# Final output projection (the seven-product join and its eight-token tail): operand preparation on ScalarE and the matmuls on TensorE

A Trainium2 kernel in raw Bass, reviewed for correctness before it was run.

## The reference

~~~python
import jax, jax.numpy as jnp
from jax import lax
import numpy as np
D_MODEL = 1024
BATCH = 1
SEQ = 2048
DEPTH = 1
DEC_BATCH = 8
DEC_SEQ = 1
PAST_LEN = 2048
PAGE_SIZE = 128
N_HEADS = 8
QK_NOPE = 128
QK_ROPE = 64
V_DIM = 128
Q_RANK = 256
KV_RANK = 128
ATT_WIDTH = N_HEADS * V_DIM
SOFTMAX_SCALE = (QK_NOPE + QK_ROPE) ** -0.5
ROPE_BASE = 10000.0
Q_BLOCK = 128
NEG_INF = -1e30
POOL_WINDOWS = (2, 4, 8, 16)
N_POOL_GROUPS = 4
POOL_GROUP_DIM = 128
POOL_WIDTH = N_POOL_GROUPS * POOL_GROUP_DIM
POOL_HIST = 15
EPS = 1e-6
OFF_KV = Q_RANK
OFF_KR = OFF_KV + KV_RANK
OFF_ZA = OFF_KR + QK_ROPE
OFF_UP = OFF_ZA + ATT_WIDTH
OFF_ZP = OFF_UP + POOL_WIDTH
OFF_GA = OFF_ZP + POOL_WIDTH
OFF_GP = OFF_GA + D_MODEL
IN_COLS = OFF_GP + D_MODEL
SPLIT_POINTS = (OFF_KV, OFF_KR, OFF_ZA, OFF_UP, OFF_ZP, OFF_GA, OFF_GP)
kernel_name = "mla_pool_gated_hybrid_step"
def rmsnorm(x, g):
    xf = x.astype(jnp.float32)
    y = xf * lax.rsqrt(jnp.mean(xf * xf, axis=-1, keepdims=True) + EPS)
    return (y * g.astype(jnp.float32)).astype(x.dtype)
def rope(x, pos):
    half = QK_ROPE // 2
    inv = ROPE_BASE ** (-jnp.arange(half, dtype=jnp.float32) / half)
    ang = pos.astype(jnp.float32)[:, None] * inv[None, :]
    shape = (1, pos.shape[0]) + (1,) * (x.ndim - 3) + (half,)
    cos = jnp.cos(ang).reshape(shape)
    sin = jnp.sin(ang).reshape(shape)
    xf = x.astype(jnp.float32)
    x1, x2 = xf[..., :half], xf[..., half:]
    return jnp.concatenate([x1 * cos - x2 * sin, x2 * cos + x1 * sin], axis=-1).astype(x.dtype)
def mla_attend(q_abs, q_r, q_pos, ckv, kr, k_pos):
    s = (jnp.einsum('bqhr,bkr->bhqk', q_abs, ckv).astype(jnp.float32)
         + jnp.einsum('bqhp,bkp->bhqk', q_r, kr).astype(jnp.float32)) * SOFTMAX_SCALE
    mask = q_pos[:, None] >= k_pos[None, :]
    s = jnp.where(mask[None, None], s, NEG_INF)
    p = jax.nn.softmax(s, axis=-1).astype(ckv.dtype)
    return jnp.einsum('bhqk,bkr->bqhr', p, ckv)
def blocked_causal_mla(q_abs, q_r, pos, ckv, kr):
    b, L = q_abs.shape[0], q_abs.shape[1]
    nb = L // Q_BLOCK
    qa_b = q_abs.reshape(b, nb, Q_BLOCK, N_HEADS, KV_RANK).swapaxes(0, 1)
    qr_b = q_r.reshape(b, nb, Q_BLOCK, N_HEADS, QK_ROPE).swapaxes(0, 1)
    qp_b = pos.reshape(nb, Q_BLOCK)
    def one_block(args):
        qa, qr, qp = args
        return mla_attend(qa, qr, qp, ckv, kr, pos)
    o = lax.map(one_block, (qa_b, qr_b, qp_b))
    return o.swapaxes(0, 1).reshape(b, L, N_HEADS, KV_RANK)
def pool_mixer(u, hist, pos, w_pool, pool_scale):
    L = u.shape[1]
    u_ext = jnp.concatenate([hist, u], axis=1)
    cs = jnp.cumsum(u_ext.astype(jnp.float32), axis=1)
    cs = jnp.pad(cs, ((0, 0), (1, 0), (0, 0)))
    end = cs[:, POOL_HIST + 1:POOL_HIST + 1 + L]
    groups = []
    for g, w in enumerate(POOL_WINDOWS):
        lo, hi = g * POOL_GROUP_DIM, (g + 1) * POOL_GROUP_DIM
        start = cs[:, POOL_HIST + 1 - w:POOL_HIST + 1 - w + L, lo:hi]
        cnt = jnp.minimum(w, pos + 1).astype(jnp.float32)[None, :, None]
        groups.append((end[..., lo:hi] - start) / cnt)
    pooled = jnp.concatenate(groups, axis=-1) - u.astype(jnp.float32)
    pooled = pooled.astype(u.dtype).reshape(u.shape[0], L, N_POOL_GROUPS, POOL_GROUP_DIM)
    mixed = jnp.einsum('bsgc,gcd->bsgd', pooled, w_pool).reshape(u.shape[0], L, POOL_WIDTH)
    return mixed * pool_scale, u_ext[:, -POOL_HIST:]
def mixer_layer(x, pos0, pool_hist, past_ckv, past_kr,
                g_pre, w_in, g_q, w_uq, g_kv, w_uk, w_uv, w_o_att,
                w_pool, pool_scale, w_o_pool, w_out):
    b, L, _ = x.shape
    h = rmsnorm(x, g_pre)
    z = h @ w_in
    q_lat, kv_lat, k_r, z_att, u_pool, z_pool, g_att, g_pool = jnp.split(z, SPLIT_POINTS, axis=-1)
    pos = pos0 + jnp.arange(L, dtype=jnp.int32)
    q = (rmsnorm(q_lat, g_q) @ w_uq).reshape(b, L, N_HEADS, QK_NOPE + QK_ROPE)
    q_nope = q[..., :QK_NOPE]
    q_r = rope(q[..., QK_NOPE:], pos)
    q_abs = jnp.einsum('bshn,rhn->bshr', q_nope, w_uk)
    ckv_new = rmsnorm(kv_lat, g_kv)
    kr_new = rope(k_r, pos)
    if past_ckv is None:
        o_lat = blocked_causal_mla(q_abs, q_r, pos, ckv_new, kr_new)
    else:
        ckv_all = jnp.concatenate([past_ckv, ckv_new], axis=1)
        kr_all = jnp.concatenate([past_kr, kr_new], axis=1)
        k_pos = jnp.arange(ckv_all.shape[1], dtype=jnp.int32)
        o_lat = mla_attend(q_abs, q_r, pos, ckv_all, kr_all, k_pos)
    o = jnp.einsum('bshr,rhv->bshv', o_lat, w_uv).reshape(b, L, ATT_WIDTH)
    y_att = (o * jax.nn.silu(z_att)) @ w_o_att
    p, pool_state = pool_mixer(u_pool, pool_hist, pos, w_pool, pool_scale)
    y_pool = (p * jax.nn.silu(z_pool)) @ w_o_pool
    merged = jax.nn.sigmoid(g_att) * y_att + jax.nn.sigmoid(g_pool) * y_pool
    x = x + merged @ w_out
    return x, ckv_new, kr_new, pool_state
def setup_inputs(seed: int = 0) -> dict:
    key = jax.random.key(seed)
    ks = jax.random.split(key, 24)
    n_pages = PAST_LEN // PAGE_SIZE
    n_used = DEC_BATCH * n_pages
    n_phys = n_used + n_used // 4
    def nrm(k, shape, scale):
        return jax.random.normal(k, shape, dtype=jnp.float32) * scale
    def gain(k, shape):
        return 1.0 + 0.05 * jax.random.normal(k, shape, dtype=jnp.float32)
    page_table = jax.random.permutation(ks[0], n_phys)[:n_used].reshape(DEC_BATCH, n_pages).astype(jnp.int32)
    return {
        "x_prompt": nrm(ks[1], (BATCH, SEQ, D_MODEL), 1.0),
        "x_sample": nrm(ks[2], (DEC_BATCH, DEC_SEQ, D_MODEL), 1.0),
        "cache_ckv": nrm(ks[3], (DEPTH, n_phys, PAGE_SIZE, KV_RANK), 1.0),
        "cache_krope": nrm(ks[4], (DEPTH, n_phys, PAGE_SIZE, QK_ROPE), 1.0),
        "state_pool": nrm(ks[5], (DEPTH, DEC_BATCH, POOL_HIST, POOL_WIDTH), 1.0),
        "page_table": page_table,
        "g_pre": gain(ks[6], (DEPTH, D_MODEL)),
        "w_in": nrm(ks[7], (DEPTH, D_MODEL, IN_COLS), D_MODEL ** -0.5),
        "g_q": gain(ks[8], (DEPTH, Q_RANK)),
        "w_uq": nrm(ks[9], (DEPTH, Q_RANK, N_HEADS * (QK_NOPE + QK_ROPE)), Q_RANK ** -0.5),
        "g_kv": gain(ks[10], (DEPTH, KV_RANK)),
        "w_uk": nrm(ks[11], (DEPTH, KV_RANK, N_HEADS, QK_NOPE), KV_RANK ** -0.5),
        "w_uv": nrm(ks[12], (DEPTH, KV_RANK, N_HEADS, V_DIM), KV_RANK ** -0.5),
        "w_o_att": nrm(ks[13], (DEPTH, ATT_WIDTH, D_MODEL), ATT_WIDTH ** -0.5),
        "w_pool": nrm(ks[14], (DEPTH, N_POOL_GROUPS, POOL_GROUP_DIM, POOL_GROUP_DIM), POOL_GROUP_DIM ** -0.5),
        "pool_scale": gain(ks[15], (DEPTH, POOL_WIDTH)),
        "w_o_pool": nrm(ks[16], (DEPTH, POOL_WIDTH, D_MODEL), POOL_WIDTH ** -0.5),
        "w_out": nrm(ks[17], (DEPTH, D_MODEL, D_MODEL), D_MODEL ** -0.5),
        "g_final": gain(ks[18], (D_MODEL,)),
    }
def reference(x_prompt, x_sample, cache_ckv, cache_krope, state_pool, page_table,
              g_pre, w_in, g_q, w_uq, g_kv, w_uk, w_uv, w_o_att,
              w_pool, pool_scale, w_o_pool, w_out, g_final):
    dec_b = x_sample.shape[0]
    past_len = page_table.shape[1] * cache_ckv.shape[2]
    xp, xs = x_prompt, x_sample
    ckv_p, kr_p, pool_p, ckv_s, kr_s, pool_s = [], [], [], [], [], []
    for l in range(DEPTH):
        lw = (g_pre[l], w_in[l], g_q[l], w_uq[l], g_kv[l], w_uk[l], w_uv[l], w_o_att[l],
              w_pool[l], pool_scale[l], w_o_pool[l], w_out[l])
        hist0 = jnp.zeros((xp.shape[0], POOL_HIST, POOL_WIDTH), dtype=xp.dtype)
        xp, c_p, k_p, s_p = mixer_layer(xp, 0, hist0, None, None, *lw)
        past_ckv = cache_ckv[l][page_table].reshape(dec_b, past_len, KV_RANK)
        past_kr = cache_krope[l][page_table].reshape(dec_b, past_len, QK_ROPE)
        xs, c_s, k_s, s_s = mixer_layer(xs, past_len, state_pool[l], past_ckv, past_kr, *lw)
        ckv_p.append(c_p); kr_p.append(k_p); pool_p.append(s_p)
        ckv_s.append(c_s); kr_s.append(k_s); pool_s.append(s_s)
    y_prompt = rmsnorm(xp, g_final)
    y_sample = rmsnorm(xs, g_final)
    return (y_prompt, y_sample, jnp.stack(ckv_p), jnp.stack(kr_p), jnp.stack(pool_p),
            jnp.stack(ckv_s), jnp.stack(kr_s), jnp.stack(pool_s))
_drawn_inputs = setup_inputs
def setup_inputs(seed=0):
    import zlib
    import numpy as np
    out = dict(_drawn_inputs(seed))
    spreads = {}
    factors = {'cache_ckv': 5.279, 'cache_krope': 8.0, 'g_q': 8.0, 'pool_scale': 4.223}
    for name, (base, spread) in spreads.items():
        noise = np.random.default_rng([zlib.crc32(name.encode()), seed]).standard_normal(out[name].shape)
        drawn = base * np.exp(spread * noise) if base else spread * noise
        out[name] = __import__('jax').numpy.asarray(drawn.astype(out[name].dtype))
    for name, factor in factors.items():
        out[name] = (out[name] * factor).astype(out[name].dtype)
    return out
~~~

## The kernel before

This version passed the check below.

Parts that the change does not touch are left out, as marked.

~~~python
import math
from contextlib import ExitStack
import numpy as np
import concourse.bass as bass
from concourse import mybir
f32 = mybir.dt.float32
f32r = mybir.dt.float32r
i32 = mybir.dt.int32
ALU = mybir.AluOpType
ACT = mybir.ActivationFunctionType
AX = mybir.AxisListType
P = 128
D = 1024
KD = D // P
SEQ = 2048
NDEC = 8
NH = 8
NOPE = 128
ROPE = 64
R = 128
QR = 256
KQ = QR // P
PAST = 2048
PAGE = 128
NPAGES = PAST // PAGE
NPHYS = NDEC * NPAGES + NDEC * NPAGES // 4
NG = 4
HIST = 15
WINDOWS = (2, 4, 8, 16)
EPS = 1e-6
SCALE = float((NOPE + ROPE) ** -0.5)
NEG = -1e30
PT = SEQ // P
NT = PT + 1
ROWS = NT * P
LAT = QR + R + ROPE
ABS = NH * R
QROPE = NH * ROPE
QCOLS = QROPE + ABS
NS, NTB, NPT = 3, 3, 4
PART = 8
SMALL = 8
FIRST_TILES = (2, 0, 3, 1)
RUN = PAST // P
QUAD = 4
PAD = P // QUAD
EARLY_N, EARLY_R = 4, 3
ROWS_N, ROWS_R = 3, 2
HG = 4
NGRP = NH // HG
T = 412
NC = -(-(SEQ + NDEC) // T)
TOK = NC * T
NSUB = -(-T // P)
BLOCKS = tuple(min(P, T - s * P) for s in range(NSUB))
WHOLE = T // P
REST = T - WHOLE * P
TAIL = 23
HD = KD // 2
NAP, HA = 4, 258
TA = 2 * HA
TOKA = NAP * TA
LAST = SEQ - (NAP - 1) * TA
PAIRS = 2 * NG + KD
UNIT = HD * P
FIRST_SUMS = SMALL + 2
# ... lines 67 to 86 left out
def after(e, *waits):
    for sem, value in waits:
        wait(e, sem, value)
def three_products(pe, out, stationary, moving, depth, first=True, last=True, again=False):
    for k in range(depth):
        for a, b in ((0, 0), (0, 1), (1, 0)):
# ... lines 93 to 96 left out
TILES = (NT - 1,) + tuple(range(PT))
WIDTHS = (NDEC,) + PT * (P,)
GROUPS_Q = ((0, 1, 2),) + tuple((n, n + 1) for n in range(3, NT, 2))
GROUP_OF = {n: k for k, members in enumerate(GROUPS_Q) for n in members}
OFFSET = {n: sum(WIDTHS[a] for a in members if a < n) for members in GROUPS_Q for n in members}
NQ = tuple(sum(WIDTHS[n] for n in members) for members in GROUPS_Q)
WIDE_Q = max(NQ)
NARROW = 32
RING = 4
# ... lines 106 to 135 left out
def project(nc, io, keep, block):
    with ExitStack() as ctx:
        def sb(name, shape, dt=f32):
            return ctx.enter_context(nc.sbuf_tensor("a_" + name, shape, dt))
        def sem(name):
            return ctx.enter_context(nc.semaphore("a_" + name))
# ... lines 142 to 186 left out
        FIRST, CONSTS = 16 * 3, 16 * 5
# ... lines 188 to 208 left out
        LAST_STEP, ABSORB_STEP, PIECES = NT + 3, 2, KD // 2
# ... lines 210 to 279 left out
        def _(pool):
# ... lines 281 to 328 left out
            for u in range(READY):
                query_low(pool, keep, u)
            pool.wait_ge(q_ok, len(parts))
            pool.wait_ge(keep["q_ok"], READY)
        @block.scalar
# ... lines 334 to 411 left out
        def _(dve):
# ... lines 413 to 444 left out
            for i in range(1, LAST_STEP + 1):
# ... lines 446 to 460 left out
                def rotation():
                    for k, a in halves(i):
# ... lines 463 to 473 left out
                        else:
                            for n, bank in enumerate(part.banks):
                                dve.tensor_tensor(qcos[:, n, 0:width], ps_q[bank][:, 0:width], turn[:, k % 2, 0, 0:width],
                                                  ALU.mult)
                                last = dve.tensor_tensor(qsin[:, n, 0:width], ps_q[bank][:, 0:width],
                                                         turn[:, k % 2, 1, 0:width], ALU.mult)
                            last.then_inc(qcos_ok, 1)
                        dve.wait_ge(qcos_ok, part.count)
                        wait(dve, q_out[a], stores(k))
# ... lines 483 to 501 left out
                if i == ABSORB_STEP:
                    dve.wait_ge(wq_hi, PIECES + 5)
                    split(dve, wq[:, 1, :, 0:QROPE], wq_f[:, :, :], wq[:, 0, :, 0:QROPE]).then_inc(weights_ok, 1)
            dve.wait_ge(q_ok, len(parts))
            dve.wait_ge(kr_ok, NT)
            dve.wait_ge(qout_d, sum(part.heads is None for part in parts))
# ... lines 508 to 577 left out
QUERY = 5 * 16
READY = 2
# ... lines 580 to 737 left out
def attend(nc, io, keep, early, block):
    with ExitStack() as ctx:
        def sb(name, shape, dt=f32):
            return ctx.enter_context(nc.sbuf_tensor("b_" + name, shape, dt))
        def sem(name):
            return ctx.enter_context(nc.semaphore("b_" + name))
# ... lines 744 to 849 left out
        def _(pool):
# ... lines 851 to 853 left out
            def add_quarters(n):
# ... lines 855 to 857 left out
                of, to = quarters[n % 2], sums[n % 2]
                pool.tensor_tensor(to[:, 0, :], of[:, 2, :], of[:, 3, :], ALU.add).then_inc(added, 1)
                pool.tensor_tensor(to[:, 2, :], of[:, 0, :], of[:, 2, :], ALU.subtract).then_inc(added, 1)
                pool.wait_ge(added, 4 * n + 1)
                pool.tensor_tensor(to[:, 1, :], to[:, 0, :], of[:, 0, :], ALU.subtract).then_inc(added, 1)
                pool.wait_ge(added, 4 * n + 3)
                pool.tensor_tensor(to[:, 3, :], of[:, 1, :], to[:, 1, :], ALU.subtract).then_inc(added, 1)
            for u in range(READY, units):
                query_low(pool, keep, u)
# ... lines 867 to 1021 left out
TURNED_AHEAD = 2
# ... lines 1023 to 1048 left out
TILE_PAIRS = pair_tiles()
TILES_LAST = last_tiles()
NTILE = len(TILES_LAST)
SLOTS = slot_order()
SLOT = {step: s for s, step in enumerate(SLOTS)}
FIRST = len(SLOTS)
UNITS = FIRST + 2 * NTILE * NC
WS, WR, LEAD = 6, 4, 3
SUM_OF = {5: 0, 6: 1, 7: 2, 3: 3}
QUARTER_OF = {1: 0, 2: 1, 4: 3}
A_BANK, B_BANK, C_BANK = (4, 0), (1, 2), 3
PM_BANK = (5, 6)
# ... lines 1061 to 1067 left out
def merge_ahead(nc, ctx, keep, early):
    def sem(name):
        return ctx.enter_context(nc.semaphore("d_" + name))
# ... lines 1071 to 1163 left out
def early_decode(nc, ctx):
    def sb(name, shape, dt=f32):
        return ctx.enter_context(nc.sbuf_tensor("e_" + name, shape, dt))
    early = {name: ctx.enter_context(nc.semaphore("e_" + name))
             for name in ("pages_in", "rows_ok", "q_in", "q_zero", "q_ok", "turned_c", "turned_r")}
    early["cache_in"] = [ctx.enter_context(nc.semaphore(f"e_cache_in{s}")) for s in range(NDEC)]
# ... lines 1170 to 1184 left out
def decode(nc, io, keep, early, ahead):
    with ExitStack() as ctx:
        def sb(name, shape, dt=f32):
            return ctx.enter_context(nc.sbuf_tensor("c_" + name, shape, dt))
        def sem(name):
            return ctx.enter_context(nc.semaphore("c_" + name))
# ... lines 1191 to 1195 left out
        NCT, NRT = len(ps_c), len(ps_r)
        GROUPS, CHUNKS = NDEC // QUAD, RUN // 4
        STEPS = GROUPS * CHUNKS
# ... lines 1199 to 1229 left out
        AHEAD_H = (4, 5, 6, 7)
# ... lines 1231 to 1351 left out
        def _(pe):
# ... lines 1353 to 1429 left out
            pe.wait_ge(w_ok, 1)
            product(pe, ahead, 0).then_inc(unit_ok, 1)
            turn_latents(1)
POOLED, POOL_MM = 3, 4
UV_FIRST = 54
LAST_BANK, OP_BANK, UV_BANK, JUNK_BANK = (7, 3), (4, 2), (5, 6), (5, 6, 7)
UV_AT = 13
RAW_ORDER = (21, 22, 23, 18, 19, 20, 24, 25, 26, 27)
GROUPS_C, TAIL_C = 8, 2056 - 2048
TWO, HALF = 2 * P, D // 2
def join_order():
    steps = [(0, 1), (0, 2), (0, 6), (0, 5), (0, 7)]
    for g in range(1, GROUPS_C):
        steps += [(g, 1), (g - 1, 4), (g - 1, 3), (g, 2), (g, 6), (g, 5), (g, 7)]
    last = GROUPS_C - 1
    return steps + [(GROUPS_C, 1), (last, 4), (last, 3), (GROUPS_C, 2)]
JOIN = join_order()
JOIN_SLOT = {step: n for n, step in enumerate(JOIN)}
MOVED = (("w_quarters", 0), ("w_quarters", 2), ("w_moved", 1), ("w_moved", 0), ("w_moved", 2), ("w_moved", 3),
         ("w_quarters", 3))
MOVED_OF = {1: 0, 2: 1, 6: 2, 5: 3, 7: 4, 4: 5, 3: 6}
KEPT_OF = {1: 0, 2: 1, 4: 2, 5: 3, 6: 4, 7: 5, 3: 6}
NMOVED = HD * len(MOVED)
# ... lines 1453 to 1460 left out
def merge(nc, io, keep, ahead):
    with ExitStack() as ctx:
        def at(first, name, shape, dt=f32):
            return nc.alloc_sbuf_tensor_at("d_" + name, shape, dt, offset=first)
        def sem(name):
            return ctx.enter_context(nc.semaphore("d_" + name))
# ... lines 1467 to 1521 left out
        wide_at += [ws_at + n * chunk_at for n in range(5)] + [over_at + n * chunk_at for n in range(3)]
        moved = [at(first, f"moved{n}", [P, 2, HALF], f32r) for n, first in enumerate(wide_at)]
        quarters = at(wide_at[0], "quarters", [P, 4, HALF])
        changed = at(wide_at[2], "changed", [P, 4, HALF])
        moved_f = [at(where["gap"] + n * piece, f"moved_f{n}", [P, HALF]) for n in range(2)]
        raw_at = {m: t_at[0] + (n * piece if n < 3 else 8 * NH * T - (len(RAW_ORDER) - n) * piece)
                  for n, m in enumerate(RAW_ORDER)}
        raw = {m: at(first, f"raw{m}", [P, HALF]) for m, first in raw_at.items()}
        assert raw_at[23] + piece <= raw_at[18]
        gfin = at(where["gap"], "gfin", [P, D])
# ... lines 1532 to 1536 left out
        y0_at = p1c_at + piece + 7168
        kept = [[[at(kept_at[2 * i + a], f"kept0_{i}_{a}", [P, 7, P], f32r) for a in range(2)] for i in range(HD)],
                [[at(t_at[0] + (2 * i + a) * 3584, f"kept1_{i}_{a}", [P, 7, P], f32r) for a in range(2)]
                 for i in range(HD)]]
# ... lines 1541 to 1547 left out
        y_tail = at(staged_at[0], "y_tail", [P, D])
        tail_f = at(staged_at[1], "tail_f", [P, KD, TAIL_C])
        tail = at(staged_at[1] + 256, "tail", [P, 2, KD, TAIL_C], f32r)
        stat = at(where["gap"] + 2 * piece, "stat", [P, 2, 4, 2])
        half_c = at(where["gap"] + 2 * piece + 64, "half_c", [P, 1])
        w_in, w_hi, w_ok, unit_ok = ahead["w_in"], ahead["w_hi"], ahead["w_ok"], ahead["unit_ok"]
        h_in, h_ok = ahead["h_in"], ahead["h_ok"]
        evicted, added, sig_ok, mul_ok = sem("evicted"), sem("added"), sem("sig_ok"), sem("mul_ok")
        out_out = [*keep["h_out"], *keep["q_out"]]
        OUT_BASE = (16 * ((NT + 1) // 2), 16 * (NT // 2), 16 * NT, 16 * NT)
# ... lines 1558 to 1561 left out
        GP_BASE = 16 * NT
        ol_in, zs_in = keep["q_in"][0:2], keep["o_out"]
        OL_BASE, ZS_BASE = QUERY * (PT * NGRP // 2 - 3), 16 * PT * NGRP // 2
# ... lines 1565 to 1568 left out
        SA_BASE = (8 * PAIRS, 8 * PAIRS, 0, 0)
# ... lines 1570 to 1574 left out
        MOVED_BASE = (GP_BASE + 16 * NG * NAP, 0)
        RAW_BASE = MOVED_BASE[0] + 16 * 9
        NG_ALL = NAP * PAIRS
# ... lines 1578 to 1584 left out
        OUTS = len(out_number)
# ... lines 1586 to 1598 left out
        M_BASE = tuple(base + 16 * OUTS // 4 for base in OUT_BASE)
        quarters_in, changed_out = h_in
        H_BASE = QUERY + 16 * HD * NAP
        t_ok, added_t = ahead["t_ok"], 4 * HD * NAP
        moved_hi, moved_ok, MOVED_HI, MOVED_OK = const_hi, const_lo, 2, 3
        staged_in, STAGED_BASE = ol_in, OL_BASE + 16 * NC * NH // 2
        TURN_BASE = added_t + 4 * HD
        kept_hi, kept_ok, KEPT_BASE = ahead["h_hi"], h_ok, 3 * HD * NAP
        EV_BASE, ADD_BASE = len(evict_count), len(add_count)
        evict_join = {step: EV_BASE + n + 1 for n, step in enumerate(step for step in JOIN if step[1] in (1, 6, 7)
# ... lines 1609 to 1620 left out
        H_STEP = {PAIRS * (c - 1) + 3 + 2 * i: HD * c + i for c in range(1, NAP) for i in range(HD)}
        LOAD_H = {SLOT[g - 1, 5]: q for g, q in H_STEP.items()}
        STORE_SECOND = {SLOT[g, 4] + 5: g for g in range(NG_ALL) if kind_of(g) != "U"}
        STORE_FIRST = {SLOT[g, 3] + 6: g for g in range(NG_ALL) if kind_of(g) != "U"}
        STORE_POOL = {SLOT[g + POOL_MM + 1, 1]: g for g in pool_groups}
        LOAD_OL = {value_slot(0, h - 2) + 4: (0, h) for h in range(NH)}
        LOAD_OL |= {unit_slot(c - 1, 7 + 2 * h if h < 4 else 13 + h): (c, h) for c in range(1, NC) for h in range(NH)}
        LOAD_ZS = {value_slot(0, h - 1) + 4: (0, h) for h in range(NH)}
        LOAD_ZS |= {unit_slot(c - 1, 8 + 2 * h if h < 4 else 14 + h): (c, h) for c in range(1, NC) for h in range(NH)}
        VALUE = {value_slot(c, step): (c, step) for c in range(NC) for step in range(NH + 2)}
        LOAD_GP = {SLOT[58, 1]: 0} | {unit_slot(c, 2): c for c in range(1, NC)}
        SPLIT_GP = {SLOT[60, 5]: 0} | {unit_slot(c, 5): c for c in range(1, NC)}
        LOAD_SA = {unit_slot(c, n + (1 if c else 3)): (c, n) for c in range(NC) for n in range(KD) if c or n >= 4}
        LOAD_SP = {unit_slot(c, 10 + n if n < 4 else 16 + n): (c, n) for c in range(NC) for n in range(KD)}
        STORE_M = {unit_slot(c, 21 + n): (c, n) for c in range(NC) for n in range(KD)}
        LOAD_QUARTERS = {unit_slot(k // 2, 3 if k % 2 == 0 else 8): k for k in range(HD)}
        STORE_CHANGED = {unit_slot(k // 2, 7 if k % 2 == 0 else 12): k for k in range(HD)}
        SPLIT_MOVED = {unit_slot(2 + m // 6, 1 + 2 * (m % 6)): m for m in range(12)}
        SPLIT_MOVED |= {unit_slot(NC - 1, 1 + 2 * m): 12 + m for m in range(6)}
        LOAD_MOVED = {s: m for s, m in SPLIT_MOVED.items()}
        LOAD_STAGED = {unit_slot(NC - 1, at): i for i, at in enumerate((2, 4, 10, 12))}
        SPLIT_STAGED = {unit_slot(NC - 1, at): i for i, at in enumerate((4, 6, 12, 14))}
        LOAD_RAW = {unit_slot(NC - 1, 19 + k): (2 * k, 2 * k + 1) for k in range(5)}
        SPLIT_RAW = {unit_slot(NC - 1, 21): (21,), unit_slot(NC - 1, 22): (22, 23), UNITS - 1: (18, 19, 20, 24)}
        JOIN_RAW = {(0, 1): (25, 26, 27)}
        JOIN_STAGED = {(0, 1): (0, 1), (0, 2): (2,), (0, 6): (3,)}
        for g in range(1, GROUPS_C - 1):
            JOIN_STAGED |= {(g - 1, 3): (0, 1), (g, 2): (2,), (g, 6): (3,)}
        CARRY = {SLOT[PAIRS * c + 10, 5]: c for c in range(NAP - 1)}
        LOAD_WUV, SPLIT_WUV = SLOT[46, 5], SLOT[49, 1]
        staged_row = lambda n: staged[n % (2 if n < HD else 3)]
        pair_of = lambda g, p: g + 2 if p == 3 else g + 1
        latents = lambda rows, c, h: rows[h % (4 if c else 2)]
        block = ctx.enter_context(nc.Block())
        @block.sync
        def _(sp):
# ... lines 1657 to 1671 left out
            def load_moved(m):
                source, part = MOVED[m // HD]
                wait(sp, moved_ok, MOVED_OK + m - 1 if m >= 2 else 0)
                sp.dma_start(moved_f[m % 2][:, :], io[source][m % HD, part, :, :]).then_inc(moved_in[m % 2], 16)
            def load_raw(m):
                source, part = MOVED[m // HD]
                sp.dma_start(raw[m][:, :], io[source][m % HD, part, :, :]).then_inc(raw_in, 16)
            def load_staged(q, i):
                n = HD * q + i
                if n >= 2:
                    sp.wait_ge(kept_ok, KEPT_BASE + (n - 1 if n < HD else max(n - 2, HD)))
                if n >= 2:
                    sp.wait_ge(staged_in[n % 2], STAGED_BASE + 48 * (n // 2))
                st, first, sem_ = staged_row(n), q * TWO, staged_in[n % 2]
                sp.dma_start(st[:, 0, :], io["mg"][:, i, first + P:first + TWO]).then_inc(sem_, 16)
                sp.dma_start(st[:, 1, :], io["mg"][:, i, first:first + P]).then_inc(sem_, 16)
# ... lines 1688 to 1705 left out
            for s in range(UNITS):
# ... lines 1707 to 1745 left out
                if s in LOAD_OL:
# ... lines 1747 to 1749 left out
                    if n == NH + 2:
                        sp.wait_ge(unit_ok, FIRST)
                    sp.wait_ge(ol_in[h % 2], OL_BASE + 16 * (n // 2))
                    if c == NC - 1 and h == 0:
# ... lines 1754 to 1781 left out
                if s in LOAD_QUARTERS:
                    k = LOAD_QUARTERS[s]
                    sp.wait_ge(unit_ok, FIRST)
                    wait(sp, t_ok, added_t + 4 * k if k else 0)
                    sp.dma_start(quarters[:, :, :], io["w_quarters"][k, :, :, :].rearrange("q p c -> p q c")
# ... lines 1787 to 1798 left out
                if s in LOAD_RAW:
                    if LOAD_RAW[s][0] == 0:
                        sp.wait_ge(unit_ok, tile_slot(NC - 1, KD, 0))
                        sp.wait_ge(moved_ok, MOVED_OK + 18)
                    for n in LOAD_RAW[s]:
# ... lines 1804 to 1806 left out
            load_staged(1, 0)
            sp.wait_ge(unit_ok, UNITS)
            load_staged(1, 1)
            load_staged(1, 2)
# ... lines 1811 to 1813 left out
            for n, (g, p) in enumerate(JOIN):
                sp.wait_ge(unit_ok, UNITS + n)
                if p == 1 and 2 <= g < GROUPS_C:
                    store_y(g - 2)
# ... lines 1818 to 1829 left out
                if (g, p) == (GROUPS_C - 1, 2):
                    sp.wait_ge(kept_ok, KEPT_BASE + HD * GROUPS_C)
                    sp.wait_ge(staged_in[0], STAGED_BASE + 48 * HD * GROUPS_C // 2)
                    sp.dma_start(tail_f[:, :, :], io["mg"][:, :, SEQ:SEQ + TAIL_C]).then_inc(staged_in[0], 16)
                    sp.wait_ge(x_in, 32 * (GROUPS_C - 1))
                    sp.dma_start(y_tail[0:TAIL_C, :], io["x"][SEQ:SEQ + TAIL_C, :]).then_inc(zs_in[0], 16)
# ... lines 1836 to 1841 left out
        def _(act):
# ... lines 1843 to 1859 left out
                    act.wait_ge(mul_ok, mul_count[g, 1] - 1)
                act.wait_ge(added, add_count[g, 3])
                act.activation(to[:, :], cm[g % 2][:, :], ACT.Sigmoid).then_inc(sig_ok, 1)
            def value_step(c, step):
                if step < NH:
                    h = step
                    act.wait_ge(ol_in[h % 2], OL_BASE + 16 * (c * (NH // 2) + h // 2 + 1))
                    wait(act, uv_ok, c * NH + h - 1)
                    act.activation(ols[h % 2][:, 0, :], latents(olf, c, h)[:, :], ACT.Copy).then_inc(ol_hi, 1)
                if 2 <= step < NH + 2:
                    h = step - 2
                    act.wait_ge(gated_ok, c * NH + h + 1)
                    act.activation(gat[:, 0, h, :], gated[:, :], ACT.Copy).then_inc(gated_hi, 1)
            def high_moved(m):
                act.wait_ge(moved_in[m % 2], MOVED_BASE[m % 2] + 16 * (m // 2 + 1))
                act.activation(moved[m][:, 0, :], moved_f[m % 2][:, :], ACT.Copy).then_inc(moved_hi, 1)
            def high_raw(m):
                act.wait_ge(raw_in, RAW_BASE + 16 * len(RAW_ORDER))
                act.activation(moved[m][:, 0, :], raw[m][:, :], ACT.Copy).then_inc(moved_hi, 1)
            def high_staged(q, i):
                n = HD * q + i
                if n == 1:
                    act.wait_ge(gp_lo, NC)
                if n == HD:
                    act.wait_ge(moved_ok, MOVED_OK + NMOVED)
                act.wait_ge(t_ok, TURN_BASE + 4 * n + 4)
                act.activation(kept[q % 2][i][0][:, :, :], staged_row(n)[:, 1:8, :], ACT.Copy).then_inc(kept_hi, 1)
            def squares(q):
                act.wait_ge(added, add_join[q, 3])
                if q >= 2:
                    act.wait_ge(rinv_ok, 3 * (q - 1))
                for t in range(2):
                    for part in range(2):
                        n = 4 * q + 2 * t + part
                        wait(act, ss_ok, n - 2)
                        act.activation(bank[JUNK_BANK[n % 3]][:, :], y[q % 2][t][:, part * HALF:part * HALF + HALF], ACT.Square,
                                       accum_out=stat[:, q % 2, part, t:t + 1]).then_inc(ss_ok, 1)
            for s, (g, p) in enumerate(SLOTS):
                act.wait_ge(unit_ok, s + 1)
                if p == 1:
                    wait(act, added, add_count[g - 1, 7] if g else 0)
                    act.activation(p1[:, :], bank[A_BANK[g % 2]][:, 0:HA], ACT.Copy).then_inc(evicted, 1)
# ... lines 1902 to 1937 left out
            for c in range(NC):
                for j, (kind, n) in enumerate(TILES_LAST):
                    for a in range(2):
                        s = tile_slot(c, j, a)
                        act.wait_ge(unit_ok, s + 1)
                        if s + LEAD < UNITS:
                            unit_high(act, ahead, s + LEAD)
# ... lines 1945 to 1955 left out
            for n, (g, p) in enumerate(JOIN):
                act.wait_ge(unit_ok, UNITS + n + 1)
                if g < GROUPS_C:
                    if p == 1:
                        act.wait_ge(*((added, add_join[g - 1, 7]) if g else (m_ok, NC * KD)))
                        act.activation(p1c[:, :], bank[A_BANK[g % 2]][:, :], ACT.Copy).then_inc(evicted, 1)
                    if p == 6:
                        if g:
                            act.wait_ge(added, add_join[g - 1, 3])
                        act.activation(u2c[:, :], bank[A_BANK[g % 2]][:, :], ACT.Copy).then_inc(evicted, 1)
                    if p == 7:
                        act.wait_ge(added, add_join[g, 5])
                        act.activation(p1c[:, :], bank[A_BANK[g % 2]][:, :], ACT.Copy).then_inc(evicted, 1)
                for m in JOIN_RAW.get((g, p), ()):
                    high_raw(m)
                for i in JOIN_STAGED.get((g, p), ()):
                    high_staged(pair_of(g, p), i)
                if (g, p) == (GROUPS_C - 1, 6):
                    act.wait_ge(staged_in[0], STAGED_BASE + 48 * HD * GROUPS_C // 2 + 16)
                    act.activation(tail[:, 0, :, :], tail_f[:, :, :], ACT.Copy).then_inc(kept_hi, 1)
                if p == 3:
                    squares(g)
            act.wait_ge(added, add_join[GROUPS_C, 2])
            act.wait_ge(rinv_ok, 3 * (GROUPS_C - 1))
            for part in range(2):
                n = 4 * GROUPS_C + part
                act.wait_ge(ss_ok, n - 2)
                act.activation(bank[JUNK_BANK[n % 3]][0:TAIL_C, :], y_tail[0:TAIL_C, part * HALF:part * HALF + HALF], ACT.Square,
                               accum_out=stat[0:TAIL_C, 0, part, 0:1]).then_inc(ss_ok, 1)
        @block.gpsimd
        def _(pool):
            pool.memset(half[:, :], -0.5).then_inc(win_step, 1)
            done = [1]
            def own(instruction):
                done[0] += 1
# ... lines 1991 to 2023 left out
            def change(k):
                pool.wait_ge(quarters_in, H_BASE + 16 * k + 16)
                if k:
                    pool.wait_ge(changed_out, H_BASE + 16 * k)
                of, to, before = quarters, changed, added_t + 4 * k
                pool.tensor_tensor(to[:, 0, :], of[:, 1, :], of[:, 0, :], ALU.subtract).then_inc(t_ok, 1)
                pool.tensor_tensor(to[:, 2, :], of[:, 3, :], of[:, 1, :], ALU.subtract).then_inc(t_ok, 1)
                pool.wait_ge(t_ok, before + 1)
                pool.tensor_tensor(to[:, 1, :], of[:, 3, :], to[:, 0, :], ALU.subtract).then_inc(t_ok, 1)
                pool.wait_ge(t_ok, before + 3)
                pool.tensor_tensor(to[:, 3, :], of[:, 2, :], to[:, 1, :], ALU.subtract).then_inc(t_ok, 1)
            def staged_sums(q, i):
                n = HD * q + i
                st, before = staged_row(n), TURN_BASE + 4 * n
                pool.wait_ge(staged_in[n % 2], STAGED_BASE + 48 * (n // 2 + 1))
                pool.tensor_tensor(st[:, 4, :], st[:, 0, :], st[:, 3, :], ALU.add).then_inc(t_ok, 1)
# ... lines 2040 to 2080 left out
        def _(dve):
# ... lines 2082 to 2117 left out
            def low_moved(m):
                dve.wait_ge(moved_hi, MOVED_HI + m + 1)
                split(dve, moved[m][:, 1, :], moved_f[m % 2][:, :], moved[m][:, 0, :]).then_inc(moved_ok, 1)
            def low_raw(m):
                dve.wait_ge(moved_hi, MOVED_HI + 18 + RAW_ORDER.index(m) + 1)
                split(dve, moved[m][:, 1, :], raw[m][:, :], moved[m][:, 0, :]).then_inc(moved_ok, 1)
            def low_staged(q, i):
                n = HD * q + i
                dve.wait_ge(kept_hi, KEPT_BASE + n + 1)
                split(dve, kept[q % 2][i][1][:, :, :], staged_row(n)[:, 1:8, :], kept[q % 2][i][0][:, :, :]
                      ).then_inc(kept_ok, 1)
            def quarter(g, t, part):
# ... lines 2130 to 2137 left out
            for s, (g, p) in enumerate(SLOTS):
                dve.wait_ge(unit_ok, s + 1)
                if p == 2:
                    dve.wait_ge(evicted, evict_count[g, 1])
# ... lines 2142 to 2192 left out
            for c in range(NC):
                for j, (kind, n) in enumerate(TILES_LAST):
                    for a in range(2):
                        s = tile_slot(c, j, a)
                        dve.wait_ge(unit_ok, s + 1)
                        if kind == "OA" and a == 1:
                            dve.wait_ge(sa_in[n % 4], SA_BASE[n % 4] + 16 * (2 * c + n // 4 + 1))
# ... lines 2200 to 2223 left out
            for n, (g, p) in enumerate(JOIN):
                if (g, p) == (GROUPS_C, 2):
                    scale(GROUPS_C - 1)
                dve.wait_ge(unit_ok, UNITS + n + 1)
                a_bank, b_bank = bank[A_BANK[g % 2]][:, :], bank[B_BANK[g % 2]][:, :]
                if g == GROUPS_C:
# ... lines 2230 to 2258 left out
                if (g, p) == (GROUPS_C - 1, 6):
                    dve.wait_ge(kept_hi, KEPT_BASE + HD * GROUPS_C + 1)
                    split(dve, tail[:, 1, :, :], tail_f[:, :, :], tail[:, 0, :, :]).then_inc(kept_ok, 1)
            dve.wait_ge(rinv_ok, 3 * GROUPS_C + 3)
            dve.scalar_tensor_tensor(y_tail[0:TAIL_C, :], y_tail[0:TAIL_C, :], stat[0:TAIL_C, 0, 3, 0:1], gfin[0:TAIL_C, :],
                                     ALU.mult, ALU.mult).then_inc(y_ok, 1)
        @block.tensor
        def _(pe):
            def value_product(c, h):
                pe.wait_ge(ol_ok, c * NH + h + 1)
                wait(pe, gated_ok, c * NH + h - 1)
                if c == 0 and h == 0:
                    pe.wait_ge(const_lo, 3)
                    pe.wait_ge(gated_p, len(pool_groups))
                three_products(pe, bank[UV_BANK[h % 2]][:, 0:T], lambda a, _: wuv[:, a, h, :],
                               lambda b, _: ols[h % 2][:, b, :], 1).then_inc(uv_ok, 1)
            for s, (g, p) in enumerate(SLOTS):
                if s:
# ... lines 2277 to 2292 left out
                    if p == 3:
                        pe.wait_ge(added, add_count[g, 7])
                    product(pe, ahead, s).then_inc(unit_ok, 1)
                if p == 1 and g - POOL_MM in pool_groups:
                    n, pg = pool_at(g - POOL_MM), (g - POOL_MM) % PAIRS
# ... lines 2298 to 2301 left out
                    for part in range(2):
                        mm = three_products(pe, bank[PM_BANK[part]][:, 0:HA], lambda a, _: wpl[:, a, pg, :],
                                            lambda b, _: pool2[:, b, HA * part:HA * part + HA], 1)
                    mm.then_inc(pm_ok, 1)
                if s in VALUE and 1 <= VALUE[s][1] <= NH:
                    value_product(0, VALUE[s][1] - 1)
            for c in range(NC):
                for j, (kind, n) in enumerate(TILES_LAST):
                    for a in range(2):
# ... lines 2311 to 2313 left out
                        if kind == "OP":
                            if (c, n, a) == (0, 0, 0):
                                pe.wait_ge(added, len(add_count))
                                pe.wait_ge(sig_ok, len(sig_count))
                            if n == 0:
                                pe.wait_ge(gp_lo, c + 1)
                            wait(pe, yp_ok, c * KD + 2 * n + a - 1)
                            three_products(pe, bank[OP_BANK[a]][:, 0:T], lambda part, k: w[:, part, k, :],
                                           lambda part, k: gpl[:, part, k, :], NG).then_inc(unit_ok, 1)
                        else:
                            if n == 0:
                                pe.wait_ge(gated_lo, c * NH + (NH if a else HD))
                            if a == 0:
                                wait(pe, ya_ok, c * KD + n - 1)
                            three_products(pe, bank[LAST_BANK[n % 2]][:, 0:T], lambda part, k: w[:, part, k, :],
                                           lambda part, k: gat[:, part, HD * a + k, :], HD, first=a == 0, last=a == 1
                                           ).then_inc(unit_ok, 1)
                        if s in VALUE and 1 <= VALUE[s][1] <= NH:
                            value_product(c + 1, VALUE[s][1] - 1)
            def tail_product(out, pairs):
                for n, (k0, block_of) in enumerate(pairs):
                    mm = three_products(pe, out, lambda a, k: tail[:, a, k0 + k, :],
                                        lambda b, k: moved[HD * block_of + k][:, b, :], HD,
                                        first=n == 0, last=n == len(pairs) - 1)
                mm.then_inc(unit_ok, 1)
            pe.wait_ge(yp_ok, NC * KD)
            pe.wait_ge(ya_ok, NC * KD)
            for g, p in JOIN:
                if g == GROUPS_C:
                    pe.wait_ge(kept_ok, KEPT_BASE + HD * GROUPS_C + 1)
                    if p == 1:
                        pe.wait_ge(added, add_join[GROUPS_C - 1, 2])
                        tail_product(bank[C_BANK][0:TAIL_C, :], ((0, MOVED_OF[1]), (HD, MOVED_OF[2])))
                    else:
                        pe.wait_ge(added, add_join[GROUPS_C - 2, 4])
                        tail_product(bank[A_BANK[0]][0:TAIL_C, :], ((0, MOVED_OF[1]), (0, MOVED_OF[5]), (HD, MOVED_OF[3])))
                    continue
                if g == 0:
                    pe.wait_ge(moved_ok, MOVED_OK + {5: HD * MOVED_OF[5] + HD, 7: 18 + 5}.get(p, HD * MOVED_OF[p] + HD))
                if p == 1:
                    pe.wait_ge(kept_ok, KEPT_BASE + HD * g + HD)
                    if g >= 2:
                        pe.wait_ge(added, add_join[g - 2, 4])
                if p == 2 and g:
                    pe.wait_ge(added, add_join[g - 1, 2])
                if p in (6, 7):
                    pe.wait_ge(evicted, evict_join[g, 1 if p == 6 else 6])
                if p == 4:
                    pe.wait_ge(evicted, evict_join[g, 7])
                if p == 5 and g >= 2:
                    pe.wait_ge(added, add_join[g - 2, 3])
                if p == 3:
                    pe.wait_ge(added, add_join[g, 7])
                to = bank[C_BANK if p == 2 else (B_BANK if p in (5, 3) else A_BANK)[g % 2]][:, :]
                of = kept[g % 2]
                three_products(pe, to, lambda a, k: of[k][a][:, KEPT_OF[p], :],
                               lambda b, k: moved[HD * MOVED_OF[p] + k][:, b, :], HD, first=p in (1, 2, 5),
                               again=p in (6, 7, 4, 3)).then_inc(unit_ok, 1)
def finish(outs):
    y = outs["y"]
    tail = outs["u_tail"].transpose(2, 1, 0).reshape(TAIL, NG * P)
    state = np.concatenate([outs["hist_out"], tail[HIST:, None, :]], axis=1)
    return (y[None, :SEQ], y[SEQ:SEQ + NDEC, None], outs["ckv"][None, None, :SEQ], outs["krope"][None, None, :SEQ],
            tail[None, None, :HIST], outs["ckv"][None, SEQ:SEQ + NDEC, None],
            outs["krope"][None, SEQ:SEQ + NDEC, None], state[None])
def build(nc, io):
    with ExitStack() as ctx:
        def sb(name, shape, dt=f32):
            return ctx.enter_context(nc.sbuf_tensor(name, shape, dt))
        keep = {
            "from": -(-nc.sbuf_base // 32) * 32 + 4 * P,
            "ident": sb("ident", [P, P]),
            "dead": nc.sbuf_base,
# ... lines 2387 to 2392 left out
        for name in ("ckv_out", "kr_out", "q_hi", "q_half", "q_ok"):
            keep[name] = ctx.enter_context(nc.semaphore("k_" + name))
        keep["h_out"] = [ctx.enter_context(nc.semaphore(f"k_h_out{n}")) for n in range(2)]
        keep["q_out"] = [ctx.enter_context(nc.semaphore(f"k_q_out{n}")) for n in range(2)]
        keep["q_in"] = [ctx.enter_context(nc.semaphore(f"k_q_in{n}")) for n in range(2)]
        keep["mask_in"] = ctx.enter_context(nc.semaphore("k_mask_in"))
        keep["o_out"] = [ctx.enter_context(nc.semaphore(f"k_o_out{n}")) for n in range(2)]
# ... lines 2400 to 2406 left out
        keep["qw_in"] = [ctx.enter_context(nc.semaphore(f"k_qw_in{n}")) for n in range(4)]
        keep["qh_in"] = [ctx.enter_context(nc.semaphore(f"k_qh_in{n}")) for n in range(2)]
        keep["sums_out"] = [ctx.enter_context(nc.semaphore(f"k_sums_out{n}")) for n in range(2)]
        keep["s_ok"] = ctx.enter_context(nc.semaphore("k_s_ok"))
        keep["ps"] = [ctx.enter_context(nc.psum_tensor(f"b_ps{n}", [P, 512], f32)) for n in range(8)]
# ... lines 2412 to 2442 left out
INPUTS = ("x", "x_t", "x_t0", "turn", "w_lat", "w_uq_t", "w_uk_t", "w_uq_rope", "g_pre", "g_kv", "g_q", "cos", "sin", "mask", "ident",
          "w_pairs", "w_last", "w_quarters", "w_uv", "w_pool", "pool_scale", "head", "hist", "hist_t", "g_final",
          "pages", "page_part", "own", "cache_ckv", "cache_krope")
OUTPUTS = {"ckv": (ROWS, R), "krope": (ROWS, ROPE), "y": (NC * T, D), "u_tail": (P, NG, TAIL),
           "hist_out": (NDEC, HIST - 1, NG * P)}
SCRATCH = {"olat": (P, NH, TOK), "w_sums": (PAIRS, 4, P, UNIT), "w_moved": (HD, 4, P, HALF), "mg": (P, KD, NC * T), "zs": (P, NH, TOKA), "sa": (P, KD, TOKA),
           "sp": (P, KD, TOKA), "gp": (P, NG, TOKA), "ht": (P, KD, ROWS), "q": (NT, P, NGRP, HG + 2, P)}
def laid_out(x_prompt, x_sample, cache_ckv, cache_krope, state_pool, page_table, g_pre, w_in, g_q, w_uq,
# ... lines 2451 to 2458 left out
    angle = np.tile(pos[:, None] * inv[None, :], (1, 2))
# ... lines 2460 to 2490 left out
    own = c(own.reshape(NDEC // QUAD, P, NDEC).transpose(1, 0, 2))
    turn = np.zeros((len(GROUPS_Q), P, 2, WIDE_Q), np.float32)
    for k, members in enumerate(GROUPS_Q):
        for n in members:
            a = angle[TILES[n] * P:TILES[n] * P + WIDTHS[n], :ROPE // 2].T
            at = slice(OFFSET[n], OFFSET[n] + WIDTHS[n])
            turn[k, :, 0, at], turn[k, :, 1, at] = np.tile(np.cos(a), (HG, 1)), np.tile(np.sin(a), (HG, 1))
# ... lines 2498 to 2524 left out
def kernel(**inputs):
# ... lines 2526 to 2529 left out
    io = {name: nc.dram_tensor("in_" + name, arrays[name].shape, mybir.dt.from_np(arrays[name].dtype),
                               kind="ExternalInput").ap() for name in INPUTS}
    for shapes, kind in ((OUTPUTS, "ExternalOutput"), (SCRATCH, "Internal")):
        for name, shape in shapes.items():
            io[name] = nc.dram_tensor("out_" + name, shape, f32, kind=kind).ap()
# ... lines 2535 to 2540 left out
~~~

## The change

The last phase multiplies the merged activations by the output weights through a seven-product scheme. Until now each product was formed from float32r high and low parts in three matmuls. This version keeps the full fp32 value in the slot that held the high part, by writing it through an f32 view. Each three-matmul group then becomes one plain fp32 matmul per contraction block, for both the main groups and the eight decode rows. Synchronisation, buffers and the low-part pass stay as they were.

~~~diff
--- before.py
+++ after.py
@@ -1871,20 +1871,20 @@
                     act.wait_ge(gated_ok, c * NH + h + 1)
                     act.activation(gat[:, 0, h, :], gated[:, :], ACT.Copy).then_inc(gated_hi, 1)
             def high_moved(m):
                 act.wait_ge(moved_in[m % 2], MOVED_BASE[m % 2] + 16 * (m // 2 + 1))
-                act.activation(moved[m][:, 0, :], moved_f[m % 2][:, :], ACT.Copy).then_inc(moved_hi, 1)
+                act.activation(moved[m][:, 0, :].bitcast(f32), moved_f[m % 2][:, :], ACT.Copy).then_inc(moved_hi, 1)
             def high_raw(m):
                 act.wait_ge(raw_in, RAW_BASE + 16 * len(RAW_ORDER))
-                act.activation(moved[m][:, 0, :], raw[m][:, :], ACT.Copy).then_inc(moved_hi, 1)
+                act.activation(moved[m][:, 0, :].bitcast(f32), raw[m][:, :], ACT.Copy).then_inc(moved_hi, 1)
             def high_staged(q, i):
                 n = HD * q + i
                 if n == 1:
                     act.wait_ge(gp_lo, NC)
                 if n == HD:
                     act.wait_ge(moved_ok, MOVED_OK + NMOVED)
                 act.wait_ge(t_ok, TURN_BASE + 4 * n + 4)
-                act.activation(kept[q % 2][i][0][:, :, :], staged_row(n)[:, 1:8, :], ACT.Copy).then_inc(kept_hi, 1)
+                act.activation(kept[q % 2][i][0][:, :, :].bitcast(f32), staged_row(n)[:, 1:8, :], ACT.Copy).then_inc(kept_hi, 1)
             def squares(q):
                 act.wait_ge(added, add_join[q, 3])
                 if q >= 2:
                     act.wait_ge(rinv_ok, 3 * (q - 1))
@@ -1971,9 +1971,9 @@
                 for i in JOIN_STAGED.get((g, p), ()):
                     high_staged(pair_of(g, p), i)
                 if (g, p) == (GROUPS_C - 1, 6):
                     act.wait_ge(staged_in[0], STAGED_BASE + 48 * HD * GROUPS_C // 2 + 16)
-                    act.activation(tail[:, 0, :, :], tail_f[:, :, :], ACT.Copy).then_inc(kept_hi, 1)
+                    act.activation(tail[:, 0, :, :].bitcast(f32), tail_f[:, :, :], ACT.Copy).then_inc(kept_hi, 1)
                 if p == 3:
                     squares(g)
             act.wait_ge(added, add_join[GROUPS_C, 2])
             act.wait_ge(rinv_ok, 3 * (GROUPS_C - 1))
@@ -2331,11 +2331,12 @@
                         if s in VALUE and 1 <= VALUE[s][1] <= NH:
                             value_product(c + 1, VALUE[s][1] - 1)
             def tail_product(out, pairs):
                 for n, (k0, block_of) in enumerate(pairs):
-                    mm = three_products(pe, out, lambda a, k: tail[:, a, k0 + k, :],
-                                        lambda b, k: moved[HD * block_of + k][:, b, :], HD,
-                                        first=n == 0, last=n == len(pairs) - 1)
+                    for k in range(HD):
+                        mm = pe.matmul(out, tail[:, 0, k0 + k, :].bitcast(f32),
+                                       moved[HD * block_of + k][:, 0, :].bitcast(f32), start=n == 0 and k == 0,
+                                       stop=n == len(pairs) - 1 and k == HD - 1)
                 mm.then_inc(unit_ok, 1)
             pe.wait_ge(yp_ok, NC * KD)
             pe.wait_ge(ya_ok, NC * KD)
             for g, p in JOIN:
@@ -2365,11 +2366,13 @@
                 if p == 3:
                     pe.wait_ge(added, add_join[g, 7])
                 to = bank[C_BANK if p == 2 else (B_BANK if p in (5, 3) else A_BANK)[g % 2]][:, :]
                 of = kept[g % 2]
-                three_products(pe, to, lambda a, k: of[k][a][:, KEPT_OF[p], :],
-                               lambda b, k: moved[HD * MOVED_OF[p] + k][:, b, :], HD, first=p in (1, 2, 5),
-                               again=p in (6, 7, 4, 3)).then_inc(unit_ok, 1)
+                for k in range(HD):
+                    mm = pe.matmul(to, of[k][0][:, KEPT_OF[p], :].bitcast(f32),
+                                   moved[HD * MOVED_OF[p] + k][:, 0, :].bitcast(f32), start=p in (1, 2, 5) and k == 0,
+                                   stop=k == HD - 1, skip_group_check=p in (6, 7, 4, 3))
+                mm.then_inc(unit_ok, 1)
 def finish(outs):
     y = outs["y"]
     tail = outs["u_tail"].transpose(2, 1, 0).reshape(TAIL, NG * P)
     state = np.concatenate([outs["hist_out"], tail[HIST:, None, :]], axis=1)
~~~

## The check

The check is the build for the chip, then a run in the instruction-level simulator with its race detector on. The run must end, and the outputs must be finite and agree with the reference within bounds. The ways it can end:

A. it passes
B. a data race: two accesses to the same memory (SBUF, PSUM or DRAM) that nothing orders, a PSUM bank conflict among them
C. a semaphore race: a wait that different increments can meet, or an increment or clear that is not ordered with a wait and can change what the wait sees
D. deadlock or hang: instructions wait on each other for ever, whether the build finds the cycle, the simulator stops, or the run times out
E. NaN or inf turns up in an output or on the way
F. wrong values: finite, but they differ from the reference by more than the check allows
G. a read of memory that was never written or still holds another tile's data, or an access out of bounds
H. the build refuses the kernel: no space, an operand or instruction that the hardware rules do not allow, or a check of the builder such as low-precision accumulation
I. the chip stops the program with an error

## The review, before the run

**Are all operands full fp32?** A matmul that read a slot still rounded to float32r would lose its low part and give wrong values.
- `moved` has 28 tiles (`HD * len(MOVED)`, 4 × 7). `SPLIT_MOVED` covers 0–17, and `RAW_ORDER` covers 18–27.
- Their ScalarE writers are `high_moved` and `high_raw`, and both now write through `.bitcast(f32)`.
- `kept` highs come from `high_staged`, and the tail high from the copy at `(GROUPS_C - 1, 6)`. Both are changed as well.
- No visible matmul still reads these tiles as float32r. `value_product` and the OP/OA products use other tiles.

**Low parts.** DVE still runs `split` into `[:, 1, :]`, reading a high that now equals the source. The result is zero and no matmul reads it. The pass still matters because it supplies `moved_ok` and `kept_ok`.

**RAW order.** ACT increments `moved_hi`/`kept_hi`, DVE waits for it and increments `moved_ok`/`kept_ok`, and PE waits for that.
- At g = 0, p = 7 reads tiles 16–19 and waits for 18 + 5 = 23 lows. `RAW_ORDER` begins 21, 22, 23, 18, 19, so this is enough.
- p = 4 reads 20–23 and waits for 24. The sixth raw tile is 20, so this is enough.
- p = 3 waits for all 28.
- The tail waits for `KEPT_BASE + HD * GROUPS_C + 1`, which the tail split provides.

**Reuse of `kept`.** `kept[g % 2]` is refilled for g + 2 from step (g, 3) onwards, after `act.wait_ge(unit_ok, UNITS + n + 1)`. In `join_order`, (g, 3) is the last reader for group g. The increment sits on the last matmul, and matmuls finish in order. DVE's rewrite of the unread low half stays ordered through `kept_hi`, `unit_ok` and the PE's `kept_ok` wait.

**Counts.** Each JOIN entry still gives exactly one `unit_ok` increment, from `mm.then_inc(unit_ok, 1)` after the k loop. `tail_product` gives one per call, after all pairs. No wait value or other increment changes, so no new deadlock or semaphore race appears.

**PSUM groups.** p in (1, 2, 5) starts at k = 0 and stops at k = 3. p in (6, 7, 4, 3) never starts and passes `skip_group_check`, which corresponds to the old `again`. The tail starts at n = 0, k = 0 and stops on the last pair and block. Banks and their `added`/`evicted` waits are untouched. The longer fp32 matmuls change only timing, and every reader waits on `unit_ok`.

**Shapes and legality.** The stationary operand is [128, 128], or [128, 8] in the tail. The moving operand is [128, 512] and the output is one 2 KiB bank. The Trainium skill's TensorE page allows 512 moving columns for all dtypes. float32r and f32 are both four bytes, so the bitcast keeps shape and alignment. Both matmul operands are f32, so dtypes are not mixed.

**Rounding rule for float32r.** A builder check that float32r matmul inputs come from a rounding writer would object if any float32r matmul still read these tiles. None does. Overlaid addresses already carried unrounded f32 data before the change: `raw` and `kept1` share the `t_at` region.

**Uninitialised reads.** Every high slot is written over its full extent. `kept` takes `[:, 1:8, :]` into its 7 rows, and the tail takes all of `KD` × 8. Nothing new is read.

**Numerics.** Three products drop low × low. An fp32 matmul on unrounded operands should be at least as accurate, and the sums and differences around it do not change.

**Least trust.** The mixed typing is the weakest place: f32 writes through a bitcast into tiles declared `f32r`, which DVE's `split` is then passed as float32r. A strict dtype check there would refuse the build. The body of `split` is not shown, but DVE only subtracts, and the matmuls no longer take that view.

Chances: A 90%, B 2%, C 1%, D 1%, E 1%, F 2%, G 0.5%, H 2%, I 0.5%.
Forecast: A.

## The result

The version passed the check. It also gave the right result on a Trainium2 chip.

## Which parts matter

Each of these was run through the same check:

- the change without its part at lines 1875 to 1878 (from `act.activation(moved[m][:, 0, :], moved_f[m % 2][:, :], ACT.Copy).then`) of the kernel before: passed the check
- the change without its part at lines 1886 to 1886 (from `act.activation(kept[q % 2][i][0][:, :, :], staged_row(n)[:, 1:8, :], A`) of the kernel before: passed the check
- the change without its part at lines 2369 to 2371 (from `three_products(pe, to, lambda a, k: of[k][a][:, KEPT_OF[p], :],`) of the kernel before: was refused by the build ("DOES NOT COMPILE: [INTERNAL_ERROR] [NCC_INLA001] Unhandled exception with message: === BIR verification failed === / Reason: Instruction output is consumed by FP32r matmult I-30840 but is not rounded to FP32r / Instruction: I-18069")

## Why

The change passed the check and gave the right result on a chip. It replaces a group of three float32r products per block by one fp32 matmul. The main questions were whether writers and readers still agree on dtype, and whether counts and accumulation survive the new loops.

**Writers and readers of the high slots.** The ScalarE copies now write `moved[m][:, 0, :].bitcast(f32)`, the `kept` highs and `tail[:, 0, :, :].bitcast(f32)`, none of them rounded to float32r. The matmuls read the same slots through `.bitcast(f32)`. The build has a rule for the other combination. With lines 2369 to 2371 put back to `three_products(pe, to, ...`, it stopped with "Instruction output is consumed by FP32r matmult I-30840 but is not rounded to FP32r". By this rule, the bitcast writers of `moved` and `kept` need the main matmuls changed with them; the message does not say which tile I-18069 writes.

The reverse mix is accepted. With lines 1875 to 1878 put back, `moved` highs are written as float32r and read as fp32, and the check passed. With line 1886 put back the same holds for `kept`. A build that puts back only `tail_product` should meet the same refusal, since `tail` and `moved` would be unrounded (not run).

**Numbers.** The two passing partial versions feed the single matmul one operand written as float32r, with no low part added. They stay within the bounds, so full fp32 on both sides is not needed for this check. Both parts put back together was not run. No error size is printed, so the gain in accuracy is not measured.

**Semaphore counts.** `JOIN` has 5 + 7 × 7 + 4 = 58 entries: 8 × 7 products and 2 for the tail. Readers wait for `UNITS + n + 1`. The call `mm.then_inc(unit_ok, 1)` stands after the `for k in range(HD)` loop, so each entry gives one increment. Inside the loop it would give four, and readers would start before the sum was complete (not run). In `tail_product` the increment likewise follows the loop over pairs.

**PSUM accumulation.** `start=p in (1, 2, 5) and k == 0` starts a bank once; products 6, 7, 4 and 3 continue it with `start` false and `skip_group_check`. In the tail, `start=n == 0 and k == 0` covers all pairs. The Trainium skill's PSUM page says that a first matmul clears the written-bits of its whole bank in the quadrants it writes, and overwrites its own output there. A start at every k, or at p = 6, would therefore lose the earlier partial sum (not run).

**Data ready before use.** The low pass is still issued, though no matmul shown reads its output in this phase. It carries the ordering: ScalarE raises `moved_hi` or `kept_hi`, DVE waits and raises `moved_ok` or `kept_ok`, and TensorE waits for those. For p = 7 the wait is 18 + 5; tiles 16 and 17 lie in the first 18, and 18 and 19 are fourth and fifth in `RAW_ORDER`. For p = 4 it is 24, which adds tile 20. Removing the low pass without moving these increments would leave TensorE waiting (not run).

**Reuse of `kept`.** `high_staged` for the next group of the same parity is called after `act.wait_ge(unit_ok, UNITS + n + 1)` at (g, 3), the last reader of group g in `join_order`.

The evidence does not say whether the change saves time, or what `split` now yields in the low slots.

## On a chip

A simulator pass does not by itself settle how the array rounds fp32 products or how the written-bits left by earlier kernels behave. Here the result line settles the outcome, because this version also gave the right result on a Trainium2 chip; no error size or timing from that run is shown.

## The review in hindsight

The forecast was right. The deciding step was the rounding rule: "would object if any float32r matmul still read these tiles. None does." The refused build with lines 2369 to 2371 put back shows that this check exists and that the new matmuls are what satisfy it.

One statement is too strong: "would lose its low part and give wrong values." Versions with the `moved` copies or the `kept` copy put back to float32r writes passed, so one operand written as float32r stays inside the bounds. The review gave no size for the loss against the tolerance. That error did not touch the forecast, because every writer had been converted.

The place named as least trustworthy, DVE's `split` being passed the tiles as float32r, drew no objection. The refusal message names only a float32r matmul as the consumer, which agrees with the review's reason that matmuls no longer take that view.

## What to carry to other kernels

When a kernel moves from float32r parts to plain fp32 matmuls, list every writer and every matmul reader of each tile. A float32r matmul whose operand came from an unrounded write was refused by the build here, while an fp32 matmul on a tile written as float32r was accepted. When one helper call becomes a loop, check that the increment stays outside it and that no trip after the first starts the accumulation, since a start clears the written-bits of the whole bank in the quadrants it writes. Judge a lost low part against the tolerance before calling it a wrong value.
